# A change to a kernel

A Trainium2 kernel in raw Bass. Each change is traced through the code before it is run; then its result is given, and at the end why.

## The inputs

From the reference program:

~~~python
D_MODEL = 1024
BATCH = 1
SEQ = 256
DEPTH = 1
N_MEM = 256
EPS = 1e-6
FOX_HEADS = 8
FOX_HEAD_DIM = 64
FOX_WIDTH = FOX_HEADS * FOX_HEAD_DIM
Q_BLOCK = 128
GDN_HEADS = 4
GDN_HEAD_DIM = 128
GDN_WIDTH = GDN_HEADS * GDN_HEAD_DIM
CONV_WIDTH = 4
CHUNK = 64
MIX_WIDTH = FOX_WIDTH + GDN_WIDTH
IN_PROJ_SIZES = (FOX_WIDTH, FOX_WIDTH, FOX_WIDTH, FOX_HEADS,
                 GDN_WIDTH, GDN_WIDTH, GDN_WIDTH, GDN_WIDTH, GDN_HEADS, GDN_HEADS)
IN_PROJ_WIDTH = sum(IN_PROJ_SIZES)
SPLIT_POINTS = tuple(np.cumsum(IN_PROJ_SIZES)[:-1].tolist())
MEM_HEADS = 4
MEM_HEAD_DIM = D_MODEL // MEM_HEADS
D_FF = 2816
FFN_RESIDUAL_WEIGHT = 0.5
CONV_WIDTH_2 = D_MODEL
CONV_TAPS = 31
DIFF_HEADS = 8
DIFF_HEAD_DIM = 64
DIFF_V_DIM = 2 * DIFF_HEAD_DIM
QK_WIDTH = DIFF_HEADS * 2 * DIFF_HEAD_DIM
ATTN_WIDTH = DIFF_HEADS * DIFF_V_DIM
ROPE_THETA = 500000.0
ROPE_DIM = DIFF_HEAD_DIM // 4
IN_SIZES = (CONV_WIDTH_2, CONV_WIDTH_2, QK_WIDTH, QK_WIDTH, ATTN_WIDTH, D_MODEL, D_MODEL)
def setup_inputs(seed=0):
    out = dict(first_inputs(seed))
    for name, value in second_inputs(seed + 1).items():
        if name != "x":
            out[name + "_2"] = value
    return out
def setup_inputs(seed=0):
    import zlib
    import numpy as np
    out = dict(_drawn_inputs(seed))
    spreads = {}
    factors = {'ffn1_post_norm': 3.338,
     'gdn_out_norm': 3.304,
     'mix_post_norm': 2.901,
     'mem_pre_norm': 3.858,
     'mem_kv_norm': 2.733,
     'mem_post_norm': 3.343,
     'ffn2_pre_norm': 4.346,
     'ffn2_post_norm': 6.842,
     'norm1_g_2': 6.874,
     'conv_dw_b_2': 64.0,
     'conv_ln_g_2': 43.695,
     'conv_ln_b_2': 64.0,
     'b_pw2_2': 64.0,
     'q_norm_g_2': 8.0,
     'k_norm_g_2': 8.0,
     'lambda_q1_2': 64.0,
     'lambda_k1_2': 64.0,
     'lambda_q2_2': 8.0,
     'lambda_k2_2': 8.0,
     'subln_g_2': 39.775,
     'norm2_g_2': 6.784,
     'router_bias_2': 8.0}
    for name, (base, spread) in spreads.items():
        noise = np.random.default_rng([zlib.crc32(name.encode()), seed]).standard_normal(out[name].shape)
        drawn = base * np.exp(spread * noise) if base else spread * noise
        out[name] = __import__('jax').numpy.asarray(drawn.astype(out[name].dtype))
    for name, factor in factors.items():
        out[name] = (out[name] * factor).astype(out[name].dtype)
    return out
~~~

## The kernel

This version passes the check below. Parts that the changes do not touch are left out, as marked.

~~~python
from contextlib import ExitStack
import math
import numpy as np
import concourse.bass as bass
from concourse import mybir
F32 = mybir.dt.float32
F32R = mybir.dt.float32r
I32 = mybir.dt.int32
ALU = mybir.AluOpType
ACT = mybir.ActivationFunctionType
AX = mybir.AxisListType
P = 128
D = 1024
DC = D // P
S = 256
T = S // P
EPS = 1e-6
D_FF = 2816
FB = 256
# ... lines 20 to 27 left out
LEVELS = 6
# ... lines 29 to 31 left out
        self.eng, self.own, self.count = eng, own, {}
    def __call__(self, ins, sem=None):
# ... lines 34 to 39 left out
        self.eng, self.full, self.free, self.n = eng, full, free, 0
    def fill(self):
        if self.n >= 8:
            self.eng.wait_ge(self.free, self.n - 7)
        self.n += 1
        return (self.n - 1) % 8
    def take(self):
        self.n += 1
        self.eng.wait_ge(self.full, self.n)
        return (self.n - 1) % 8
# ... lines 50 to 52 left out
class Banks:
    def __init__(self, eng, full, free, banks):
        self.eng, self.full, self.free, self.banks, self.n = eng, full, free, banks, 0
    def fill(self):
        if self.n >= len(self.banks):
            self.eng.wait_ge(self.free, self.n - len(self.banks) + 1)
        self.n += 1
        return self.banks[(self.n - 1) % len(self.banks)]
    def take(self):
        self.n += 1
        self.eng.wait_ge(self.full, self.n)
        return self.banks[(self.n - 1) % len(self.banks)]
# ... lines 65 to 79 left out
def program(nc, A, out, ctx):
# ... lines 81 to 93 left out
    ident = sb("ident", [P, P])
# ... lines 95 to 99 left out
    causal_chunk = sb("causal_chunk", [P, P])
    levels = sb("levels", [P, LEVELS, P])
    earlier = sb("earlier", [P, 8, 8])
# ... lines 103 to 109 left out
    ps = [ctx.enter_context(nc.psum_tensor(f"bank{i}", [P, 512], F32)) for i in range(8)]
    hybrid_gates = nc.dram_tensor("hybrid_gates", [2, P, T, D], F32).ap()
    def view(t, start, shape):
        v = t[:, start:start + int(np.prod(shape))]
        names = "abcd"[:len(shape)]
        if len(shape) > 1:
            v = v.rearrange(f"p ({' '.join(names)}) -> p {' '.join(names)}",
                            **{k: s for k, s in zip(names, shape)})
        return v
# ... lines 119 to 122 left out
    def every(ap, *shape):
        for _ in shape:
            ap = ap.unsqueeze(1)
        return ap.to_broadcast([ap.shape[0], *shape, ap.shape[-1]])
# ... lines 127 to 208 left out
        def take(self):
            b, full = passed[self.own]
            self.own += 1
            self.eng.wait_ge(psum_full, full)
            return b
# ... lines 214 to 261 left out
    def vec_residual(v, bank, start, order):
        g = v.gain()
        scaled = view(arena, start, (T, D))
        for t, n in order:
            at = slice(n * 512, (n + 1) * 512)
# ... lines 267 to 319 left out
    def pe_tiles_to_features(pe, src, chunks):
        banks = [pe.q.fill() for _ in range(0, chunks, 2)]
# ... lines 322 to 344 left out
    def pe_tokens(pe, lhs, n=512, bias=None):
# ... lines 346 to 367 left out
        for _ in range(2):
# ... lines 369 to 421 left out
    def ff_sems(tag):
        return [sem(f"{tag}_{x}") for x in ("gu_full", "silu_set", "hidden_set", "down_done")]
    def ff_weight_sems(tag):
        return [[sem(f"{tag}_{x}{p}") for p in range(3)] for x in ("high_set", "low_set")]
# ... lines 426 to 449 left out
    def pe_ff(pe, tag, n):
        gu_full, _, hidden_set, down_done = ff_sems(tag)
        _, low_set = ff_weight_sems(tag)
# ... lines 453 to 468 left out
        for a, j in rounds(pe.eng, n, PEEL):
# ... lines 470 to 472 left out
            for f in range(2):
                pe.eng.wait_ge(low_set[f], b + 1)
                bank = ps[4 + 2 * (a % 2) + f]
                for k in range(2):
                    for c in range(DC):
                        if a == f == k == c % 2 == 0:
                            pe.get()
                        for i, (w, x) in enumerate(PAIRS):
# ... lines 481 to 498 left out
    def vec_cut_first(v, tag, base, p):
        high_set, low_set = ff_weight_sems(tag)
        v.eng.wait_ge(high_set[p], 1)
        v.eng.tensor_tensor(ff_w[p][1][:], raw_piece(base % NS, p), ff_w[p][0][:].bitcast(F32),
                            ALU.subtract).then_inc(low_set[p], 1)
    def act_ff(ac, tag, n, base):
        gu_full, silu_set, hidden_set, down_done = ff_sems(tag)
        high_set, _ = ff_weight_sems(tag)
# ... lines 507 to 530 left out
    def vec_ff(v, tag, n, base):
        _, silu_set, hidden_set, down_done = ff_sems(tag)
        high_set, low_set = ff_weight_sems(tag)
        hidden_step = sem(f"{tag}_hidden_step")
        def cut(a, j, p):
            v.eng.wait_ge(high_set[p], a + NS * j + 1)
            high, low = last_down if p == 2 and a == n - 1 else ff_w[p]
            v.eng.tensor_tensor(low[:], raw_piece((base + a) % NS, p),
                                high[:].bitcast(F32), ALU.subtract).then_inc(low_set[p], 1)
        for a, j in rounds(v.eng, n, PEEL):
# ... lines 541 to 543 left out
            for f in range(2):
# ... lines 545 to 552 left out
                v.eng.tensor_tensor(low, hid, high.bitcast(F32), ALU.subtract)\
# ... lines 554 to 559 left out
    def dense(tag, gain_at, first, scale, shift):
# ... lines 561 to 601 left out
        def sp_part(sp):
# ... lines 603 to 605 left out
            for i in range(NF):
                at = slice(i * FB, (i + 1) * FB)
                if first and i == 0:
                    for k, w in enumerate((wg, wu)):
                        sp.eng.dma_start(wide[0][:, :, k * FB:(k + 1) * FB], w[:, :, at])\
# ... lines 611 to 615 left out
                sp.load(lambda s: [(wide[s][:, :, 0:FB], wg[:, :, at]),
                                   (wide[s][:, :, FB:2 * FB], wu[:, :, at]),
# ... lines 618 to 621 left out
    params = [(preg[:, i], A[n][0].rearrange("(p c) -> p c", c=DC)) for i, n in enumerate(
# ... lines 623 to 635 left out
    params.extend((ada_gain[:, i], A[n][0].rearrange("(p c) -> p c", c=DC))
                  for i, n in enumerate(("norm1_g_2", "norm2_g_2")))
# ... lines 638 to 652 left out
    def pe_mods(pe, which):
        pe.eng.wait_ge(c_set, 1)
        for _ in which:
            for _ in pe_mod_parts(pe, mod_full, pe.mods.fill):
# ... lines 657 to 678 left out
        both = modT[:, 2 * block:2 * block + 2]
# ... lines 680 to 689 left out
    gain_order = [n for s, n in zip("ABCD", (
        "ffn1_post_norm", "mix_post_norm", "mem_post_norm", "ffn2_post_norm")) if s in STAGES]
    BIAS0 = ARENA - D
    bias_rows, _ = carve(BIAS0, D)
# ... lines 694 to 697 left out
    GH, GD, CH = 4, 128, 64
    PAD = 3
# ... lines 700 to 702 left out
    def bank_heads(t, heads):
        n = 4 // (t + 1)
        return [[2 * (i + k) + half for k in range(n)]
                for i in range(0, heads // 2, n) for half in range(2)]
    def bank_pairs(t, heads):
        banks = bank_heads(t, heads)
        return list(zip(banks[::2], banks[1::2]))
    def mixer():
# ... lines 711 to 713 left out
        qkv, e = carve(e, T, 12, P)
        gz, e = carve(e, T, 512)
        qT, e = carve(e, GH, S)
        kT, e = carve(e, GH, S)
        kbT, e = carve(e, GH, S)
        qdT, e = carve(e, GH, S)
        dec, e = carve(e, T, GH, P)
        qd, e = carve(e, T, GH, P)
        kb, x = carve(0, T, GH, P)
        kbg, x = carve(x, T, GH, P)
        kt, x = carve(x, T, GH, P)
        X, x = carve(12 * (PAD + S), T, GH, P)
        XT, x = carve(x, T, GH, P)
        LT, x = carve(x, T, GH, P)
        fqT, fkT = (view(tail[0], i * 4 * S, (4, S)) for i in range(2))
        fv = view(tail[3], 0, (T, 512))
        tiles = [view(tail[3], D, (FH, P)), view(tail[1], 0, (FH, S))]
# ... lines 731 to 738 stand in the diff
        raw, neg, lsp = small(0, T, 16), small(32, T, 16), small(64, T, 16)
        fg, ea, beta = small(96, T, 12), small(120, 4), small(124, T, GH)
        cum = small(132, 32)
        Fq, G, Gend = small(132, T, FH), small(148, T, GH), small(156, T, GH)
        nG, eG, eT = small(164, T, GH), small(172, T, GH), small(180, T, GH)
        eEnd = small(188, T, 2, GH)
        mx, den, rden = small(204, T, FH), small(220, T, FH), small(236, T, FH)
        ss, rr = small(252, T, 8), small(268, T, 8)
        cw = small(300, 4, 12)
# ... lines 748 to 753 stand in the diff
        ogain = sb("gdn_gain", [P, GD])
        ACT_BANKS, VEC_BANKS = (0, 1, 2, 3), (4, 5, 6, 7)
        act_full, act_free = sem("mixer_act_full"), sem("mixer_act_free")
        vec_full, vec_free = sem("mixer_vec_full"), sem("mixer_vec_free")
        gates_set, gate_exps = sem("mixer_gates_set"), sem("mixer_gate_exps")
        GROUPED, RAW, LOGS, CUM, ROWS_F, DECAY = 1, 2, 3, 4, 5, 6
# ... lines 760 to 780 left out
        chunks = S // CH
        soft_blocks = [[(hd, k) for hd in range(FH) for k in range(t + 1)] for t in range(T)]
        def pool_part(eng):
# ... lines 784 to 787 left out
            for t in range(T):
                step(eng.tensor_tensor(qd[:, t], qkv[:, t, 0:4, :], along(eG[:, t], P), ALU.mult),
                     pool_set)
            for t in range(T):
                step(eng.tensor_tensor(kbg[:, t], kb[:, t], along(eG[:, t], P), ALU.mult),
                     pool_set)
                step(eng.tensor_tensor(kt[:, t], qkv[:, t, 4:8, :], along(eT[:, t], P), ALU.mult),
                     pool_set)
            eng.wait_ge(gz_set, 2)
            for t in range(T):
                step(eng.tensor_tensor(gz[:, t].rearrange("p (h d) -> p h d", h=GH),
                                       gz[:, t].rearrange("p (h d) -> p h d", h=GH),
                                       every(ogain[:], GH), ALU.mult), pool_set)
        def pe_part(pe):
            mm, tr, wait = pe.eng.matmul, pe.eng.transpose, pe.eng.wait_ge
# ... lines 803 to 807 left out
            to_vec = Banks(pe.eng, vec_full, vec_free, VEC_BANKS)
# ... lines 809 to 825 left out
            def conv_to_tokens(part):
                wait(conv_silu, part + 1)
                for t in range(T):
                    b = to_vec.fill()
                    for k in range(4):
                        ins = tr(ps[b][:, k * P:(k + 1) * P],
                                 conv[:, 4 * part + k, t * P:(t + 1) * P], ident[:])
                    ins.then_inc(vec_full, 1)
            def heads_to_features(src):
                for t in range(T):
                    b = to_vec.fill()
                    for hd in range(GH):
                        ins = tr(ps[b][:, hd * P:(hd + 1) * P], src[:, t, hd, :], ident[:])
                    ins.then_inc(vec_full, 1)
            def key_products(rhs):
# ... lines 841 to 849 stand in the diff
                for pair in bank_pairs(t, FH):
                    banks = [to_vec.fill() for _ in pair]
                    for k, both in enumerate(zip(*pair)):
                        for b, hd in zip(banks, both):
                            r = slice(FD * (hd % 2), FD * (hd % 2 + 1))
                            mm(ps[b][:, k * kw:(k + 1) * kw], fqT[r, hd // 2, t * P:(t + 1) * P],
                               fkT[r, hd // 2, 0:kw], start=True, stop=False)
                        for b, hd in zip(banks, both):
                            r0 = FD * (hd % 2)
                            ins = mm(ps[b][:, k * kw:(k + 1) * kw],
                                     ident[r0:r0 + FH, r0 + hd:r0 + hd + 1].to_broadcast([FH, P]),
                                     nF[hd % 2][:, 0:kw], start=False, stop=True)
                            if hd in (pair[0][-1], pair[1][-1]):
                                ins.then_inc(vec_full, 1)
            def soft_to_keys(t, i):
                def go():
                    wait(exps_set, t + 1)
                    b = to_act.fill()
                    for n, (hd, k) in enumerate(soft_blocks[t][i:i + 4]):
                        ins = tr(ps[b][:, n * P:(n + 1) * P], tiles[t][:, hd, k * P:(k + 1) * P],
                                 ident[:])
                    ins.then_inc(act_full, 1)
                return go
            def fox_values(t):
                def go():
                    wait(keys_set, 2 if t == 0 else 6)
                    b = to_vec.fill()
# ... lines 877 to 881 left out
                    ins.then_inc(vec_full, 1)
                return go
            def fox_to_features(i):
                def go():
                    wait(mixed, T)
                    b = to_act.fill()
                    for k in range(2):
                        c = 2 * i + k
                        for t in range(T):
                            ins = tr(ps[b][:, k * S + t * P:k * S + (t + 1) * P],
                                     mix[:, t, c * P:(c + 1) * P], ident[:])
# ... lines 893 to 895 left out
            b = to_vec.fill()
# ... lines 897 to 900 left out
            ins.then_inc(vec_full, 1)
            release.append((vec_full, to_vec.n))
            b = to_vec.fill()
            for i in range(4):
                ins = tr(ps[b][:, 12 * i:12 * i + 12], cw_rows[:, i, :], ident[0:12, 0:12])
            ins.then_inc(vec_full, 1)
# ... lines 907 to 909 left out
            b = to_vec.fill()
# ... lines 911 to 913 left out
            ins.then_inc(vec_full, 1)
# ... lines 915 to 918 left out
            b = to_vec.fill()
# ... lines 920 to 927 left out
            ins.then_inc(vec_full, 1)
            features(w, 2)
            wait(gates_set, CUM)
            b = to_vec.fill()
            for t in range(T):
                for r in (0, FD):
                    ins = mm(ps[b][r:r + FH, t * P:(t + 1) * P], Fq[:, t, :], ident[:],
                             start=True, stop=True)
            ins.then_inc(vec_full, 1)
            for t in range(T):
                b = to_vec.fill()
# ... lines 939 to 942 left out
                ins.then_inc(vec_full, 1)
# ... lines 944 to 955 left out
            heads_to_features(qkv[:, :, 4:8, :])
            heads_to_features(kb)
            features(w, 2)
            heads_to_features(qkv[:, :, 0:4, :])
            wait(qkT_set, OF_K)
            key_products(kbT)
            w = wide[pe.slot()]
            tokens(w, 0)
            wait(qkT_set, OF_Q)
            key_products(qT)
            tokens(w, 1)
            for t in range(T):
# ... lines 968 to 974 stand in the diff
            wait(fox_set, 1)
            scores(0)
            tokens(w, 0)
            scores(1)
            tokens(w, 1)
            wait(pool_set, OF_QD)
            heads_to_features(qd)
# ... lines 982 to 989 stand in the diff
                    2: [soft_to_keys(1, 0), soft_to_keys(1, 4)],
                    3: [soft_to_keys(1, 8), soft_to_keys(1, 12)],
                    4: [fox_values(0), fox_values(1)],
                    5: [mem_to_features, mem_to_features]}
            wait(pool_set, OF_KEYS)
            for k in range(1, LEVELS):
                for t in range(T):
                    wait(mb_set, 2 * k + t + 1)
                    four(t, Mb, X)
                for go in fill[k]:
                    go()
                for t in range(T):
                    wait(t1_set, 2 * (k - 1) + t + 1)
                    if k < LEVELS - 1:
                        four(t, XT, T1)
# ... lines 1005 to 1012 stand in the diff
            for n in range(chunks):
                t, r0 = n // 2, CH * (n % 2)
                r = slice(r0, r0 + CH)
                at = slice(t * P + r0, t * P + r0 + CH)
                if n:
                    wait(state_set, n + 1)
                    fresh = to_vec.fill()
                grown = to_vec.fill() if n < chunks - 1 else None
                read = to_vec.fill()
                if n:
                    for hd in range(GH):
                        ins = mm(ps[fresh][r, hd * P:(hd + 1) * P], wT[:, t, hd, r],
                                 state[:, hd, :], start=True, stop=True)
                    ins.then_inc(vec_full, 1)
                    for hd in range(GH):
                        mm(ps[read][r, hd * P:(hd + 1) * P], qdT[:, hd, at], state[:, hd, :],
                           start=hd == 0, stop=False, skip_group_check=True)
                    if n <= 2:
                        fox_to_features(n - 1)()
                    wait(fresh_set, n)
                if grown is not None:
                    for hd in range(GH):
                        ins = mm(ps[grown][:, hd * P:(hd + 1) * P], kt[r, t, hd, :],
# ... lines 1036 to 1042 stand in the diff
            wait(fox_features, 2)
            w = [wide[pe.slot()] for _ in range(2)]
            banks = [pe.q.fill() for _ in range(4)]
            def product(half):
                for n in range(2):
                    for t in range(T):
                        for c in range(4 * half, 4 * half + 4):
                            ins = mm(ps[banks[2 * n + t]][:], xT[:, c, t * P:(t + 1) * P],
                                     w[n][:, c, :], start=c == 0, stop=c == DC - 1,
                                     skip_group_check=True)
                        if half:
                            ins.then_inc(psum_full, 1)
                    if half:
                        release.append((psum_full, pe.q.n - 2 * (1 - n)))
            product(0)
            rows = [to_vec.fill() for _ in range(2)]
            for t in range(T):
                wait(mixed, T + t + 1)
                for k in range(4):
                    ins = tr(ps[rows[k // 2]][:, k % 2 * S + t * P:k % 2 * S + (t + 1) * P],
                             mix[:, t, 512 + k * P:512 + (k + 1) * P], ident[:])
                    if t and k % 2:
                        ins.then_inc(vec_full, 1)
            wait(gdn_features, 2)
            product(1)
            to_vec.emptied()
        def vec_part(v):
            e, do, wait = v.eng, v.do, v.eng.wait_ge
# ... lines 1071 to 1076 stand in the diff
            mine = Banks(e, vec_full, vec_free, VEC_BANKS)
            done = [0]
            def convolve(pair):
                wait(padded_set, pair + 1)
                for i in range(4):
                    for c in (2 * pair, 2 * pair + 1):
                        if i == 0:
# ... lines 1084 to 1095 left out
            def rows(first):
                for t in range(T):
                    b = mine.take()
                    do(cp(qkv[:, t, first:first + 4, :], view(ps[b], 0, (4, P))), vec_free)
                do(tt(scratch, qkv[:, :, first:first + 4, :], qkv[:, :, first:first + 4, :],
                      ALU.mult))
                do(e.tensor_reduce(ss[:, :, first:first + 4], scratch, AX.X, ALU.add))
            b = mine.take()
            do(cp(grouped, ps[b][:, 0:S]), vec_free)
            do(e.tensor_reduce(same_column, ident[:].rearrange(
                "p (k j) -> p j k", k=GROUPS4)[:, 0:16, :], AX.X, ALU.add))
            e.sem_inc(gates_set, 1)
            b = mine.take()
            do(cp(cw, view(ps[b], 0, (4, 12))), vec_free)
            b = mine.take()
            do(tt(raw, view(ps[b], 0, (T, 16)), every(bias16, T), ALU.add), vec_free)
# ... lines 1112 to 1117 left out
            do(tt(fg[:, :, 0:8], neg[:, :, 0:8], lsp[:, :, 0:8], ALU.subtract))
# ... lines 1119 to 1121 left out
            do(tt(fg[:, :, 8:12], fg[:, :, 8:12], every(ea, T), ALU.mult))
# ... lines 1123 to 1125 left out
            do(cp(cum, ps[b][:, 0:32]), vec_free)
            do(ts(nG, G, -1.0, None, ALU.mult))
            do(tt(eT, Gend, G, ALU.subtract))
            e.sem_inc(gates_set, 1)
            convolve(2)
            vec_mod_columns(v, 0, SCALE1, SHIFT1)
            b = mine.take()
            for i, r in enumerate((0, FD)):
                do(ts(nF[i], ps[b][r:r + FH, 0:S], -1.0, None, ALU.mult),
                   vec_free if i else None)
# ... lines 1136 to 1142 stand in the diff
            e.sem_inc(gates_set, 1)
            convolve(3)
            rows(0)
            convolve(4)
            convolve(5)
            rows(4)
            e.sem_inc(squares_set, 1)
            for t in range(T):
                b = mine.take()
                do(tt(qkv[:, t, 8:12, :], view(ps[b], 0, (4, P)), along(beta[:, t], P), ALU.mult),
                   vec_free)
# ... lines 1154 to 1156 left out
            for t in range(T):
                do(tt(qkv[:, t, 0:8, :], qkv[:, t, 0:8, :], along(rr[:, t], P), ALU.mult))
                do(tt(kb[:, t], qkv[:, t, 4:8, :], along(beta[:, t], P), ALU.mult))
            e.sem_inc(qk_scaled, 1)
            def features(dst):
                for t in range(T):
                    b = mine.take()
                    do(cp(dst[:, :, t * P:(t + 1) * P], view(ps[b], 0, (GH, P))), vec_free)
            features(kT)
            features(kbT)
            e.sem_inc(qkT_set, 1)
# ... lines 1168 to 1187 stand in the diff
                kw = (t + 1) * P
                for heads in bank_heads(t, FH):
                    b = mine.take()
                    of = slice(heads[0], heads[-1] + 1, 2)
                    do(tt(tiles[t][:, of, :], view(ps[b], 0, (len(heads), kw)),
                          along(Fq[:, t, of], kw), ALU.add), vec_free)
                diag = tiles[t][:, :, t * P:kw]
                do(tt(diag, diag, every(causal[:], FH), ALU.add))
                do(e.tensor_reduce(mx[:, t], tiles[t], AX.X, ALU.max))
# ... lines 1197 to 1200 left out
            def fox_values(t):
# ... lines 1202 to 1205 left out
                do(tt(mix[:, t, 0:512].rearrange("p (h d) -> p h d", h=FH),
                      view(ps[b], 0, (FH, FD)), along(rden[:, t, :], FD), ALU.mult), vec_free)
                e.sem_inc(mixed, 1)
            for k in range(1, LEVELS):
                for t in range(T):
                    four(lambda b: cp(T1[:, t], b))
# ... lines 1212 to 1215 left out
                for t in range(T):
                    if k < LEVELS - 1:
                        four(lambda b: tt(X[:, t], X[:, t], b, ALU.subtract))
                    four(lambda b: tt(XT[:, t], XT[:, t], b, ALU.subtract))
                    if k < LEVELS - 1:
                        level(k + 1, t)
                        e.sem_inc(mb_set, 1)
# ... lines 1223 to 1230 stand in the diff
                r = slice(r0, r0 + CH)
                if n:
                    b = mine.take()
                    do(tt(u[r, t], u[r, t], view(ps[b], 0, (GH, P))[r], ALU.subtract), vec_free)
                    e.sem_inc(fresh_set, 1)
                if n < chunks - 1:
                    b = mine.take()
                    if n == 0:
                        do(cp(state, view(ps[b], 0, (GH, P))), vec_free)
                    else:
                        do(tt(state, state, along(eEnd[:, t, n % 2, :], P), ALU.mult))
                        do(tt(state, state, view(ps[b], 0, (GH, P)), ALU.add), vec_free)
                    e.sem_inc(state_set, 1)
                b = mine.take()
                do(cp(o[r, t], view(ps[b], 0, (GH, P))[r]), vec_free)
            do(tt(sq, o, o, ALU.mult))
            do(e.tensor_reduce(oss, sq, AX.X, ALU.add))
# ... lines 1248 to 1256 left out
            for k in range(2):
                b = mine.take()
                do(cp(xT[:, 4 + 2 * k:6 + 2 * k, :], view(ps[b], 0, (2, S))), vec_free)
                e.sem_inc(gdn_features, 1)
            vec_product_residual(v, 0)
        def act_part(a):
# ... lines 1263 to 1278 left out
            def conv_part(part):
                wait(conv_set, part + 1)
                at = conv[:, 4 * part:4 * part + 4, :]
                do(f(at, at, ACT.Silu))
# ... lines 1283 to 1293 left out
            for t in range(T):
                for hd in range(GH):
                    do(f(dec[:, t, hd, :], dec[:, t, hd, :], ACT.Exp, bias=nG[:, t, hd:hd + 1]))
# ... lines 1297 to 1352 left out
    def memory():
        MH, HC = 4, 2
# ... lines 1355 to 1357 left out
        kT, e = carve(e, DC, S)
# ... lines 1359 to 1369 left out
        def pe_transposes(pe, to):
            left = list(range(0, DC, 2))
            def bank():
# ... lines 1373 to 1379 left out
                for k in range(2):
                    for t in range(T):
                        ins = pe.eng.transpose(ps[b][:, k * S + t * P:k * S + (t + 1) * P],
                                               src(c + k, t), ident[:])
# ... lines 1384 to 1419 left out
        def pe_part(pe):
            mm, tr = pe.eng.matmul, pe.eng.transpose
            pe.eng.wait_ge(mem_set, FEATURES)
            for _ in range(2):
# ... lines 1424 to 1437 left out
            for _ in range(2):
# ... lines 1439 to 1444 left out
            for t in range(T):
                for hd in range(0, MH, 2):
                    b = pe.q.fill()
                    for k in range(2):
                        for c in range(HC):
                            at = (hd + k) * HC + c
                            ins = mm(ps[b][:, k * S:(k + 1) * S], qT[:, at, t * P:(t + 1) * P],
                                     kT[:, at, :], start=c == 0, stop=c == HC - 1)
# ... lines 1453 to 1458 left out
            for t in range(T):
                pe.get()
                for hd in range(0, MH, 2):
                    b = pe.q.fill()
                    for k in range(2):
                        for m in range(T):
                            n = k * T + m
                            ins = tr(ps[b][:, n * P:(n + 1) * P],
                                     soft[:, t, hd + k, m * P:(m + 1) * P], ident[:])
# ... lines 1468 to 1482 left out
        def vec_part(v):
            e, do = v.eng, v.do
            vec_norm(v, h)
            def take(dst, n):
                for c in range(0, DC, 2):
                    b = v.q.take()
                    do(e.tensor_copy(dst[:, c:c + 2, :], view(ps[b], 0, (2, S))), psum_free)
            take(kT, 4)
# ... lines 1491 to 1562 left out
    def vec_gated_product(v, bank, gate, banks_done):
        def gated(t, n):
            at = slice(n * 512, (n + 1) * 512)
# ... lines 1566 to 1574 left out
    def hybrid():
        TAPS, MAPS, HD, HEADS = 31, 16, 64, 8
# ... lines 1577 to 1584 left out
        kT, e = carve(e, HEADS, S)
        assert e <= BIAS0
        kT0 = qk_T0 + HEADS * S
        sq = view(arena, kT0, (T, MAPS, HD))
        rot_a, rot_b = (view(arena, kT0 + i * 512, (2 * T, MAPS, 8)) for i in range(2))
        tap_rows = arena[0:TAPS + 3, qk0 + 2048:qk0 + 2048 + D]
        tiles = [view(arena, 0, (MAPS, P)), view(arena, qk0, (MAPS, S))]
# ... lines 1592 to 1596 left out
        scratch = [xn[:, 1], view(arena, qk0, (D,))]
# ... lines 1598 to 1600 left out
        vec_full, vec_free = sem("hybrid_vec_full"), sem("hybrid_vec_free")
        ACT_BANKS, VEC_BANKS = (0, 1, 2, 3), (4, 5, 6, 7)
# ... lines 1603 to 1616 left out
        sums = f32s(252, T, 2)
# ... lines 1618 to 1644 left out
        def pe_part(pe):
            mm, tr = pe.eng.matmul, pe.eng.transpose
# ... lines 1647 to 1652 left out
            to_vec = Banks(pe.eng, vec_full, vec_free, VEC_BANKS)
# ... lines 1654 to 1677 left out
            def conv_to_tokens(half):
                wait(conv_ready, half + 1)
# ... lines 1680 to 1693 left out
            def scores(t):
                kw = (t + 1) * P
                for pair in bank_pairs(t, MAPS):
                    banks = [to_vec.fill() for _ in pair]
                    for k, maps in enumerate(zip(*pair)):
                        for b, m in zip(banks, maps):
# ... lines 1700 to 1703 left out
                            if m in (pair[0][-1], pair[1][-1]):
                                ins.then_inc(vec_full, 1)
            def soft_to_keys(t):
                wait(soft_set, t + 1)
                blocks = [(hd, k) for hd in range(HEADS) for k in range(t + 1)]
                for i in range(0, len(blocks), 4):
# ... lines 1710 to 1713 left out
                    ins.then_inc(vec_full, 1)
            def values(t):
                wait(softT_set, t + 1)
                for h0 in range(0, HEADS, 4):
# ... lines 1718 to 1723 left out
                    ins.then_inc(vec_full, 1)
# ... lines 1725 to 1739 left out
            ins.then_inc(vec_full, 1)
# ... lines 1741 to 1795 left out
        def vec_part(v):
            e, do = v.eng, v.do
            tt, ts, cp, stt = e.tensor_tensor, e.tensor_scalar, e.tensor_copy, \
# ... lines 1799 to 1861 left out
            for i in range(2):
                at = slice(i * T, (i + 1) * T)
# ... lines 1864 to 1938 left out
            def conv_part(t, n):
                at = slice(n * 512, (n + 1) * 512)
# ... lines 1941 to 1968 left out
            def product(t):
                for n in range(2):
                    at = slice(n * 512, (n + 1) * 512)
# ... lines 1972 to 1982 left out
        def act_part(a):
# ... lines 1984 to 2032 left out
            for n in range(2):
                gates(gate_conv, n)
                at = slice(n * 512, (n + 1) * 512)
# ... lines 2036 to 2089 left out
    def experts():
        GROUPS, PER, TOP_GROUPS, SCALE = 8, 8, 4, 2.5
        SEATS, LANES, STEPS = 32, 4, 32
        COLS = LANES * STEPS
# ... lines 2094 to 2112 left out
        turn, e = carve(e, T, COLS)
# ... lines 2114 to 2128 left out
        more, e = carve(e, T, GROUPS, GROUPS)
# ... lines 2130 to 2173 left out
        PIECE_C = DC // 4
# ... lines 2175 to 2192 left out
        def pe_part(pe):
            mm, tr, wait = pe.eng.matmul, pe.eng.transpose, pe.eng.wait_ge
# ... lines 2195 to 2219 left out
            def shared_gu(f, k):
                for c in range(DC):
                    at = slice((2 * k + f) * P, (2 * k + f + 1) * P)
# ... lines 2223 to 2288 left out
            for t in range(T):
                at = slice(t * P, (t + 1) * P)
# ... lines 2291 to 2309 left out
            for i in range(STEPS):
                q, half = i // 2, i % 2
# ... lines 2312 to 2314 left out
                for part in range(4):
                    wait(gu_in[part], 16 * LANES * (i + 1))
                    for c in range(PIECE_C * part, PIECE_C * (part + 1)):
                        for g, s in enumerate(lanes):
                            at = half * P + g * SEATS
# ... lines 2320 to 2341 left out
                for n in range(2):
                    if more:
                        wait(packed_set, 4 * (q + 1) + 2 * half + n + 1)
# ... lines 2345 to 2361 left out
        def vec_part(v):
            e, do, wait = v.eng, v.do, v.eng.wait_ge
            tt, ts, cp = e.tensor_tensor, e.tensor_scalar, e.tensor_copy
# ... lines 2365 to 2404 left out
            few = slice(0, N_EXP)
# ... lines 2406 to 2418 left out
            do(cp(upto[few], ps[7][few, 200:204]))
            for x, per in enumerate((1.0, -1.0)):
                do(ts(share[few, x:x + 1], upto[few, 2:3], per / COLS, None, ALU.mult))
            do(tt(since[few], upto[few, 0:1], of, ALU.subtract))
            for x in range(2):
                for back in range(2):
                    lanes = slice(2 * back, 2 * back + 2)
# ... lines 2426 to 2437 left out
            do(e.tensor_reduce(total, gates, AX.X, ALU.add))
# ... lines 2439 to 2442 left out
            do(cp(rows[0:1], ps[7][0:1, 256:512]))
# ... lines 2444 to 2451 left out
            do(tt(second, first, second, ALU.subtract))
# ... lines 2453 to 2457 left out
            do(ts(offset[few], block[few, 0], since[few], -float(SEATS), ALU.subtract, ALU.mult))
# ... lines 2459 to 2462 left out
            do(cp(turnT[few], ps[6][few, 0:S]))
            do(cp(gatesT[few], ps[6][few, S:2 * S]), tables_set)
            def choose(q):
                at = slice(2 * LANES * q, 2 * LANES * (q + 1))
                for t in range(T):
                    do(tt(picks[q % 2][:, t], every(count1[:, 0:SEATS], 2 * LANES),
                          along(turn[:, t, at], SEATS), ALU.is_equal),
                       picks_set if t == T - 1 else None)
            def seats(i):
                wait(own_full, i + 1)
                do(cp(own[:, i % 2], ps[4 + i % 2][:, 256:258]), own_set)
# ... lines 2474 to 2476 left out
            do(cp(turn, view(ps[6], 0, (T, COLS))))
            do(cp(seat[:, :, :, 1], view(ps[6], S, (T, COLS))))
# ... lines 2479 to 2484 left out
            for i in range(STEPS):
                half = i % 2
                wait(silu_set, i + 1)
                do(e.scalar_tensor_tensor(hid, ps[4 + half][:, 256:512], own[:, half, 1:2], sg,
                                          ALU.mult, ALU.mult), hid_set)
                wait(hidT_full, i + 1)
                do(cp(hidT, view(ps[4 + half], 0, (2, P))), hidT_set)
                if i + 1 < STEPS:
                    seats(i + 1)
                if half and i // 2 + 2 < NOCT:
                    choose(i // 2 + 2)
                for n in range(2):
                    wait(y_high_set, 2 * i + n + 1)
                    do(tt(y_low[:, n, :], ps[6 + n][:], y_high[:, n, :].bitcast(F32),
                          ALU.subtract), y_low_set)
            vec_gated_product(v, ff_bank, gate2, routed_done)
        def act_part(a):
# ... lines 2502 to 2528 left out
            for i in range(STEPS):
                half = i % 2
                wait(gu_full, i + 1)
                do(f(sg, ps[4 + half][:, 0:256], ACT.Silu), silu_set)
                if i // 2 + 1 < NOCT:
                    for k in range(2):
                        pack(4 * (i // 2 + 1) + 2 * half + k)
# ... lines 2536 to 2538 left out
        def sp_part(sp):
# ... lines 2540 to 2549 left out
            def piece(g, x, k, **how):
                at = slice(PIECE_C * k, PIECE_C * (k + 1))
                sp.eng.dma_start(wide[slot_of(g)][:, at, :].unsqueeze(1),
                                 gu[bass.ds(x, 1), :, at, :].rearrange("e p c n -> p e c n"),
# ... lines 2554 to 2563 left out
            for g, x in enumerate(here):
# ... lines 2565 to 2567 left out
            for g, x in enumerate(here):
                last(g, x)
            for i in range(1, STEPS):
# ... lines 2571 to 2573 left out
                here = [(x, (new if g == 0 else new >> g) & 1)
                        for g, x in enumerate(experts_of(i))]
                for k in range(4):
                    wait(gu_read[k], i)
                    for g, (x, new) in enumerate(here):
                        piece(g, x, k, cond=new)
                wait(y_full, 2 * i)
                for g, (x, new) in enumerate(here):
# ... lines 2582 to 2588 left out
    def _(eng):
        pe = Pe(eng)
        eng.wait_ge(consts, 1)
        for i, (pe_part, _, _, _) in enumerate(stages):
# ... lines 2593 to 2597 left out
    def _(eng):
# ... lines 2599 to 2601 left out
        for i, (_, vec_part, _, _) in enumerate(stages):
# ... lines 2603 to 2607 left out
    def _(eng):
# ... lines 2609 to 2612 left out
        for i, (_, _, act_part, _) in enumerate(stages):
# ... lines 2614 to 2623 left out
    def _(eng):
# ... lines 2625 to 2628 left out
        half = slice(0, P // 2)
        rest = slice(P // 2, P)
# ... lines 2631 to 2635 left out
        g(eng.memset(ident[:], 0.0))
        select(ident[:], [[-1, P]], 0, 1, ALU.not_equal, 1.0)
# ... lines 2638 to 2642 left out
        g(eng.memset(tri_chunk[half, rest], 0.0))
        g(eng.memset(ones_chunk[:], 0.0))
        g(eng.memset(ones_chunk[half, half], 1.0))
        g(eng.memset(ones_chunk[rest, rest], 1.0))
        g(eng.memset(causal[:], 0.0))
        select(causal[:], [[-1, P]], 0, 1, ALU.is_ge, NEG)
        g(eng.memset(causal_chunk[:], 0.0))
        select(causal_chunk[:], [[1, P]], 0, -1, ALU.is_ge, NEG)
        g(eng.memset(causal_chunk[half, rest], NEG))
        g(eng.memset(earlier[:], 1.0))
        select(earlier[:], [[1, 8], [-1, 8]], 0, 0, ALU.is_gt, 0.0)
        g(eng.memset(levels[:], 0.0))
        for k in range(LEVELS):
            w = 1 << k
            part = levels[:, k, :].rearrange("p (i c) -> p i c", c=2 * w)[:, :, w:2 * w]
# ... lines 2658 to 2663 stand in the diff
        for k, name in enumerate(gain_order):
            if k >= 2:
                eng.wait_ge(gain_used, k - 1)
            if k == 2:
                pool_mod_columns(eng, 0)
            eng.dma_start(gainb[k % 2][:], A[name][0].partition_broadcast(P))\
# ... lines 2670 to 2678 left out
    def _(eng):
        sp = Sp(eng)
        eng.dma_start(h[:], A["x"].rearrange("b (t p) d -> p (b t) d", p=P)).then_inc(x_loaded, 16)
        for _, _, _, sp_part in stages:
# ... lines 2683 to 2696 left out
~~~

## The check

Each version is built for the chip and then run in the instruction-level simulator with its race detector on. The run must end, and the outputs must be finite and agree with the reference within bounds. A version can fail by a data race, a semaphore race, a deadlock, NaN or inf, wrong values, a read of memory that it has not written, or a refusal by the build. The simulator fills memory that was never written with NaN and refuses most reads of bytes that still belong to an earlier tile. The race detector takes semaphore waits and drains, with what follows from them, as order. Queue order serves between TensorE's matmuls and transposes, except in the row-tile case below; on another engine it does not order a compute instruction's write after an earlier compute instruction's read, whatever the distance. It also counts as data races, when nothing orders them, two engines on one PSUM bank and 32-partition quadrant, reads included; two matmuls from different row tiles of one tiling mode into one bank and quadrant; and two Pool instructions in which different Q7 cores both read or both write the same 16 partitions, the cores being counted from each operand's start partition. A wait on an engine's compute instruction covers its earlier compute instructions. Most reads of SBUF or PSUM bytes last written under another tensor's name are refused, padding included.

## Change 1, to the kernel above

~~~diff
--- before.py
+++ after.py
@@ -731,8 +731,12 @@
         softT = [view(tail[2], 0, (FH, P)), view(tail[0], 0, (2 * FH, P))]
         Mb = view(tail[2], D, (T, GH, P))
         T1, u, wT = kb, Mb, kb
+        o, sq, scratch = LT, X, qd
+        dec, X, XT, LT, Mb, T1 = (
+            wide_.rearrange("p t h d -> p (t h d)")[:, 0:T * GH * CH]
+            .rearrange("p (t h c) -> p t h c", t=T, h=GH)
+            for wide_ in (dec, X, XT, LT, Mb, T1))
         state = kbT[:, 0:2, :].rearrange("p a (b d) -> p (a b) d", b=2)
-        o, sq, scratch = LT, X, qd
         mix = xn
         def small(lo, *shape):
             return view(sm, lo, shape)
@@ -748,6 +752,8 @@
         bias16, a_log = small(350, 16), small(366, 4)
         oss, orr = small(370, T, GH), small(378, T, GH)
         nF = [xn[r:r + FH, 0, 512:512 + S] for r in (0, FD)]
+        ident_chunk = small(402, CH)
+        chunk_rows = [slice(CH * n, CH * (n + 1)) for n in range(2)]
         grouped, same_column = xn[:, 0, 0:S], small(386, 16)
         conv_step = sem("mixer_conv_step")
         cw_rows = sb("gdn_tap_rows", [12, 4, P])
@@ -841,9 +847,10 @@
                 for t in range(T):
                     b = to_vec.fill()
                     for hd in range(GH):
-                        at = slice(t * P, (t + 1) * P)
-                        ins = mm(ps[b][:, hd * P:(hd + 1) * P], kT[:, hd, at], rhs[:, hd, at],
-                                 start=True, stop=True)
+                        for n, r in enumerate(chunk_rows):
+                            at = slice(t * P + CH * n, t * P + CH * (n + 1))
+                            ins = mm(ps[b][r, hd * CH:(hd + 1) * CH], kT[:, hd, at],
+                                     rhs[:, hd, at], start=True, stop=True)
                     ins.then_inc(vec_full, 1)
             def scores(t):
                 kw = (t + 1) * P
@@ -968,7 +975,9 @@
                 wait(mb_set, t + 1)
                 b = to_vec.fill()
                 for hd in range(GH):
-                    ins = tr(ps[b][:, hd * P:(hd + 1) * P], Mb[:, t, hd, :], ident[:])
+                    for r in chunk_rows:
+                        ins = mm(ps[b][r, hd * CH:(hd + 1) * CH], Mb[r, t, hd, :], ident[r, r],
+                                 start=True, stop=True)
                 ins.then_inc(vec_full, 1)
             w = wide[pe.slot()]
             wait(gates_set, ROWS_F)
@@ -982,8 +991,9 @@
             def four(t, lhs, rhs):
                 b = to_vec.fill()
                 for hd in range(GH):
-                    ins = mm(ps[b][:, hd * P:(hd + 1) * P], lhs[:, t, hd, :], rhs[:, t, hd, :],
-                             start=True, stop=True)
+                    for r in chunk_rows:
+                        ins = mm(ps[b][r, hd * CH:(hd + 1) * CH], lhs[r, t, hd, :],
+                                 rhs[r, t, hd, :], start=True, stop=True)
                 ins.then_inc(vec_full, 1)
             mem_to_features = MEM["pe_transposes"](pe, to_act)
             fill = {1: [soft_to_keys(0, 0), soft_to_keys(0, 4)],
@@ -1005,8 +1015,21 @@
                     four(t, T1, XT)
             for t in range(T):
                 wait(mb_set, 2 * LEVELS + t + 1)
-                four(t, XT, qkv[:, :, 8:12, :])
-                four(t, kbg, XT)
+                b = to_vec.fill()
+                for hd in range(GH):
+                    for r in chunk_rows:
+                        ins = mm(ps[b][r, hd * P:(hd + 1) * P], XT[r, t, hd, :],
+                                 qkv[r, t, 8 + hd, :], start=True, stop=True)
+                ins.then_inc(vec_full, 1)
+            banks = [to_vec.fill() for _ in chunk_rows]
+            for t in range(T):
+                for hd in range(GH):
+                    for b, r in zip(banks, chunk_rows):
+                        at = (GH * t + hd) * CH
+                        ins = mm(ps[b][:, at:at + CH], kbg[r, t, hd, :], XT[r, t, hd, :],
+                                 start=True, stop=True)
+                        if t == T - 1 and hd == GH - 1:
+                            ins.then_inc(vec_full, 1)
             mem_to_features()
             mem_to_features()
             wait(state_set, 1)
@@ -1036,7 +1059,7 @@
                                  u[r, t, hd, :], start=True, stop=True)
                     ins.then_inc(vec_full, 1)
                 for hd in range(GH):
-                    ins = mm(ps[read][r, hd * P:(hd + 1) * P], dec[r, t, hd, r], u[r, t, hd, :],
+                    ins = mm(ps[read][r, hd * P:(hd + 1) * P], dec[r, t, hd, :], u[r, t, hd, :],
                              start=n == 0 and hd == 0, stop=True, skip_group_check=True)
                 ins.then_inc(vec_full, 1)
             to_act.emptied()
@@ -1071,6 +1094,7 @@
             tt, ts, cp = e.tensor_tensor, e.tensor_scalar, e.tensor_copy
             vec_norm(v, h)
             do(e.memset(qkvP[:, :, 0:PAD], 0.0))
+            do(tt(ident_chunk, ident[:, 0:CH], ident[:, CH:P], ALU.add))
             do(e.memset(bias16[:, 8:12], 0.0))
             vec_to_features_shared(v, xT, DC, preg[:, 1])
             v.feed()
@@ -1136,7 +1160,9 @@
             e.sem_inc(gates_set, 1)
             for t in range(T):
                 b = mine.take()
-                do(tt(dec[:, t], view(ps[b], 0, (GH, P)), every(causal_chunk[:], GH), ALU.add))
+                for r in chunk_rows:
+                    do(tt(dec[r, t], view(ps[b], 0, (GH, P))[r, :, r],
+                          every(causal_chunk[r, r], GH), ALU.add))
                 for n in range(2):
                     do(cp(eEnd[:, t, n, :], view(ps[b], 0, (GH, P))[:, :, CH * n + CH - 1]),
                        vec_free if n else None)
@@ -1168,20 +1194,20 @@
             features(qT)
             e.sem_inc(qkT_set, 1)
             wait(gate_exps, CHUNK_DECAYS)
-            def four(op):
+            def four(op, width=CH):
                 b = mine.take()
-                do(op(view(ps[b], 0, (GH, P))), vec_free)
+                do(op(view(ps[b], 0, (GH, width))), vec_free)
             def level(k, t):
-                do(tt(Mb[:, t], LT[:, t], every(levels[:, k, :], GH), ALU.mult))
+                do(tt(Mb[:, t], LT[:, t], every(levels[:, k, 0:CH], GH), ALU.mult))
             for t in range(T):
                 four(lambda b: tt(LT[:, t], b, dec[:, t], ALU.mult))
                 level(0, t)
-                do(tt(XT[:, t], every(ident[:], GH), Mb[:, t], ALU.subtract))
+                do(tt(XT[:, t], every(ident_chunk, GH), Mb[:, t], ALU.subtract))
                 e.sem_inc(mb_set, 1)
             for t in range(T):
                 four(lambda b: tt(dec[:, t], b, dec[:, t], ALU.mult))
             for t in range(T):
-                four(lambda b: tt(X[:, t], every(ident[:], GH), b, ALU.subtract))
+                four(lambda b: tt(X[:, t], every(ident_chunk, GH), b, ALU.subtract))
                 level(1, t)
                 e.sem_inc(mb_set, 1)
             for t in range(T):
@@ -1223,8 +1249,11 @@
                     else:
                         e.sem_inc(mb_set, 1)
             for t in range(T):
-                four(lambda b: cp(u[:, t], b))
-                four(lambda b: cp(wT[:, t], b))
+                four(lambda b: cp(u[:, t], b), P)
+            for r in chunk_rows:
+                b = mine.take()
+                do(cp(wT.rearrange("p t h c -> p (t h) c")[:, :, r], view(ps[b], 0, (T * GH, CH))),
+                   vec_free)
             e.sem_inc(state_set, 1)
             for n in range(chunks):
                 t, r0 = n // 2, CH * (n % 2)
@@ -2658,6 +2687,7 @@
             g(eng.memset(part, 1.0))
             select(part, [[-2 * w, P // (2 * w)], [0, w]], 0, 1, ALU.is_ge, 0.0)
             select(part, [[2 * w, P // (2 * w)], [0, w]], w, -1, ALU.is_gt, 0.0)
+        g(eng.tensor_copy(levels[rest, :, half], levels[rest, :, rest]))
         eng.sem_inc(consts, 1)
         for dst, src in params[PRE_GAINS:]:
             eng.dma_start(dst, src, allow_slow_non_contiguous=True).then_inc(params_loaded, 16)
~~~

### Trace

1. The diff, in order.
- Views: `o, sq, scratch = LT, X, qd` moves up and so keeps the wide views. Then `dec, X, XT, LT, Mb, T1` become `[P, 2, 4, 64]` over the first 512 of 1024 columns. `u` and `wT` stay wide.
- `ident_chunk` takes `sm` columns 402 to 466; `chunk_rows` is rows 0:64 and 64:128.
- `key_products`, the transpose of `Mb`, and `four` on PE write 256 columns in two 64-row halves.
- The `u` and `wT` products are split; `wT` fills two banks for both t.
- The `dec` read in the chunk loop loses its column slice `r`.
- VectorE writes `ident_chunk`, narrow `dec`, narrow `four`/`level`, and new `u`/`wT` copies.
- Pool copies `levels[rest, :, rest]` to `levels[rest, :, half]`.

2. Names and aliases. Does any right-hand side see a narrowed view too early? `T1, u, wT = kb, Mb, kb` and `o, sq, scratch` run first, so these are wide. The generator's tuple `(dec, X, XT, LT, Mb, T1)` is evaluated before assignment. A wide view is contiguous, `2*4*128 = 1024`; the slice 0:512 splits as `2*4*64`. Shapes agree.

3. New overlap: narrow `T1[:, 1]` is columns 256:512 of `kb`, which is `kb[:, 0, 2:4]`. Can the first `T1` write overtake Pool's reads of `kb` for `kbg`? PE has `wait(pool_set, OF_KEYS)` before `four(t, Mb, X)`, and VectorE writes `T1` only after taking that product. PE's own transposes of `kb` stand earlier in the queue and their banks were taken. Ordered.

4. `u[:, 0]` now covers both t of narrow `Mb`. The last PE readers of `Mb` are `four(0, Mb, X)` and `four(1, Mb, X)` at k = 5. VectorE took both as `T1`, then took the `T1`/`XT` products, before writing `u`. `wT` over `T1`: the last `four(t, T1, XT)` of both t were taken before `XT` was updated. `o` over `LT`: the last `level(k + 1, t)` is at k = 4; `mb_set` and later PE products that VectorE waits for lie between. These reuses are closed by the takes.

5. `ident_chunk`: `small(386, 16)` ends at 402, so it begins where `same_column` ends, and the other printed mixer slots end below. The declaration of `sm` is left out, so its width cannot be confirmed, nor can use by unseen code. It is written once by `do(tt(ident_chunk, ident[:, 0:CH], ident[:, CH:P], ALU.add))`. Row 5 gives ident[5, 0:64]; row 70 gives a one at column 6. That is the folded identity. `ident` comes from Pool before `consts`; PE waits on `consts`, and the mixer's `h` comes after an FFN whose products VectorE took. Both inputs start at partition 0.

6. `key_products`: `kT[:, hd, at]` is 128 by 64, and the output goes to rows r. For t = 1, n = 1, `at` is 192:256 and the rows are 64:128. Contraction is over 128 rows, so there is one row tile and two column tiles. All 128 rows of columns 0:256 are written, and `view(ps[b], 0, (GH, CH))` reads just those. One increment per bank, as before.

7. `Mb` transpose and PE `four`: operands on rows r, output on the same rows r. These are different row tiles in one bank. Do they meet in a quadrant? Rows 0:64 are quadrants 0 and 1, rows 64:128 are 2 and 3, and each half is always written by its own row tile. The Trainium skill's PSUM page reports measured errors for different row tiles of one mode in one bank and quadrant, and the check counts bank and quadrant too. No meeting. Every matmul has `start=True, stop=True`, so clearing bits loses no sum. The increment sits on the last matmul, of row tile 64; does it cover row tile 0? The TensorE page says matmuls complete in program order, and a wait covers earlier instructions.

8. Values: `Mb[r]` transposed times `ident[r, r]` gives out[c, j] = Mb[j, c], the chunk's transpose. `four` is a product of diagonal blocks. Both `ident` and `Mb` are F32. `dec[r, t]` takes `[r, :, r]` of the bank plus `causal_chunk[r, r]`; for row 70, columns 64:128 land at 0:64. The Exp loop adds the row's `nG` bias unchanged. Each tensor_tensor has one PSUM input, all operands starting at 0 or at 64.

9. `levels`: for k = 0..5 the block width `2 * w` is at most 64, so the rest/rest block holds the whole mask of chunk 1. The copy moves it to columns 0:64, which `levels[:, k, 0:CH]` reads. Is it ordered after the selects? Its Q7 cores count from partition 64, unlike those of full-height selects. The body of `g` is left out; however `memset(ones_chunk[:])` then `memset(ones_chunk[rest, rest])` has the same core mismatch and goes through `g`, and a memset followed by a select on the same bytes also needs a wait. The new copy uses `g` as well, and `consts` follows it. Whether `select` uses `g` is unseen.

10. End products. PE order: u for t = 0, u for t = 1, then two banks for `wT`. VectorE: two `four(..., P)`, then two takes. Four fills and four takes, as before. Could the paired fill deadlock? With four banks, the second `wT` fill needs only the bank from four fills earlier, which VectorE frees in queue order without needing the new one.

11. `wT` banks: bank 0 takes only rows 0:64, bank 1 only rows 64:128, so two row tiles never share a bank here. Columns `(4*t + hd)*64`: first 0, middle t = 1, hd = 0 at 256, last 448:512. The increments at t = 1, hd = 3 come on bank 0, then bank 1, matching take order; program-order completion makes count N mean bank 0. Output [128, 64] is kbg^T XT of that chunk, copied to `wT[..., r]`, which the loop reads as `wT[:, t, hd, r]`. The operands have waits: `pool_set` for `kbg`, `mb_set` 2*LEVELS+1 and +2 for both t of `XT`.

12. Chunk loop: n = 0 reads `dec[0:64, 0, hd, :]`, n = 2 rows 0:64 of t = 1, n = 3 rows 64:128 of t = 1. Each is 64 by 64 against `u[r]`, giving 64 rows into `ps[read][r]`. `dec` was finished before `state_set`.

13. Weighing: no printed line gives a race, a hang or a wrong index. The riskiest new access is the mixed-row-tile writing of one bank in `four`, closed by `ps[b][r, ...]` keeping each row tile in its own quadrants. What remains is the unseen width and sharing of `sm`, and the unseen `g`/`select`. The forecast is a pass.

Verdict before the run: it passes the check (chance of passing: 83 in 100).

### Result

The version passed the check. It also gave the right result on a Trainium2 chip.

## Why change 1 passed

A near version failed with a data race:

~~~text
PsumBankConflict: PSUM bank conflict (core 0): PE WRITE(bank5) and the earlier PE WRITE(bank5) both use PSUM bank 5, partitions 0-31, and nothing orders them: the earlier instruction is PE instruction #2042 and engine PE is only synchronized with PE instructions through #2025. PSUM collision: two Tensor Engine matmuls from different row tiles (stationary operands at SBUF partitions 0 and 64, tiling mode 64x128) write the same PSUM bank quadrant (partitions 0-127 and 0-127) without ordering. The PE array runs different row tiles of one tiling mode concurrently; on trn2 this is NRT error 1004 (PSUM_COLLISION) at 4 or more fp32 columns per matmul and silently wrong sums at 1-2 columns.
[cut]
~~~

From that version to this one:

~~~diff
--- before.py
+++ after.py
@@ -1022,13 +1022,12 @@
                                  qkv[r, t, 8 + hd, :], start=True, stop=True)
                 ins.then_inc(vec_full, 1)
-            banks = [to_vec.fill() for _ in range(T)]
-            for hd in range(GH):
-                for turn in range(2):
-                    for t in range(T):
-                        n = (turn + t) % 2
-                        r = chunk_rows[n]
-                        ins = mm(ps[banks[t]][:, hd * P + CH * n:hd * P + CH * (n + 1)],
-                                 kbg[r, t, hd, :], XT[r, t, hd, :], start=True, stop=True)
-                        if hd == GH - 1 and turn:
+            banks = [to_vec.fill() for _ in chunk_rows]
+            for t in range(T):
+                for hd in range(GH):
+                    for b, r in zip(banks, chunk_rows):
+                        at = (GH * t + hd) * CH
+                        ins = mm(ps[b][:, at:at + CH], kbg[r, t, hd, :], XT[r, t, hd, :],
+                                 start=True, stop=True)
+                        if t == T - 1 and hd == GH - 1:
                             ins.then_inc(vec_full, 1)
             mem_to_features()
@@ -1252,6 +1251,8 @@
             for t in range(T):
                 four(lambda b: cp(u[:, t], b), P)
-            for t in range(T):
-                four(lambda b: cp(wT[:, t], b), P)
+            for r in chunk_rows:
+                b = mine.take()
+                do(cp(wT.rearrange("p t h c -> p (t h) c")[:, :, r], view(ps[b], 0, (T * GH, CH))),
+                   vec_free)
             e.sem_inc(state_set, 1)
             for n in range(chunks):
~~~

The likeliest break was the `kbg` product. Its output `ps[b][:, at:at + CH]` spans all 128 partitions, while its operands come from rows 0:64 or 64:128, which are two row tiles. The deciding rule, from the message and the PSUM page, is that two row tiles of one tiling mode may not write one bank and quadrant without ordering. `for b, r in zip(banks, chunk_rows)` gives each row tile its own bank, and both t share it at columns `(GH * t + hd) * CH`, so nothing mixes.

The near version chose the bank by t: `ps[banks[t]][:, ...]` with `r = chunk_rows[n]`. For one head, `turn` 0 and `turn` 1 wrote the same bank from rows 0:64 and 64:128. The message names that shape: stationary operands at partitions 0 and 64, mode 64x128, both writing partitions 0-127 of bank 5. It gives instruction #2042 but no source line, so the exact pair is likely, not named. Disjoint columns and the alternation between two banks did not order the writes.

The other split products, `four` among them, write `ps[b][r, ...]`, so their row tiles stay in different quadrants. The VectorE copy was changed to match the new layout: one take per `r` in `chunk_rows`, into `wT[..., r]`.

The trace in hindsight. Step 11 decided it: it found that in the `wT` product each row tile has its own bank, and recounted the columns to 448:512 correctly. Step 7 closed `four` by quadrants.

Step 8 is false at "Each tensor_tensor has one PSUM input": `level` and the `XT` subtraction from `ident_chunk` have none, so the count is at most one.

Steps 5 and 9 rested partly on left-out lines: the width of `sm`, the wait before `ident_chunk` is formed, and the bodies of `g` and `select`. The pass settles these for the simulator, and the chip's right result for its run. Step 13 named `four` as the riskiest access; the near version failed in the `wT` product, which step 11 had closed.

To carry over. When a matmul's contraction is split into row tiles of one tiling mode, list for each PSUM bank and quadrant which row tiles write it: an output on all 128 partitions needs a bank per row tile or an ordering between them, whatever the columns.
